# A change to a kernel

A Trainium2 kernel in Tile. Each change is traced through the code before it is run; then its result is given, and at the end why.

## The inputs

From the reference program:

~~~python
D_MODEL = 1024
BATCH = 1
SEQ = 256
DEPTH = 2
N_A = DEPTH // 2
N_B = DEPTH - N_A
CONV_W = 3
N_HEADS = 8
HEAD_DIM = D_MODEL // N_HEADS
BLOCK = 256
TOPK = 3
Q_CHUNK = 32
ROT_DIM = HEAD_DIM // 4
ROPE_THETA = 500000.0
MEM_LEN = 256
MEM_HEADS = 4
MEM_HEAD_DIM = D_MODEL // MEM_HEADS
D_FF = ((8 * D_MODEL + 3 * 256 - 1) // (3 * 256)) * 256
EPS = 1e-6
kernel_name = "yoco_shortconv_moba_hybrid"
_drawn_inputs = setup_inputs
def setup_inputs(seed: int = 0) -> dict:
    key = jax.random.key(seed)
    ks = jax.random.split(key, 24)
    f32 = jnp.float32
    def w(k, shape, fan_in):
        return jax.random.normal(k, shape, f32) * (fan_in ** -0.5)
    def gain(k, shape):
        return 1.0 + 0.02 * jax.random.normal(k, shape, f32)
    x = jax.random.normal(ks[0], (BATCH, SEQ, D_MODEL), f32)
    mem = jax.random.normal(ks[1], (BATCH, MEM_LEN, D_MODEL), f32)
    offset = jax.random.randint(ks[2], (BATCH, 1), 0, 8192, dtype=jnp.int32)
    positions = offset + jnp.arange(SEQ, dtype=jnp.int32)[None, :]
    return {
        "x": x,
        "mem": mem,
        "positions": positions,
        "norm_mix": gain(ks[3], (DEPTH, D_MODEL)),
        "norm_mem": gain(ks[4], (DEPTH, D_MODEL)),
        "norm_memkv": gain(ks[5], (DEPTH, D_MODEL)),
        "norm_ffn": gain(ks[6], (DEPTH, D_MODEL)),
        "norm_final": gain(ks[7], (D_MODEL,)),
        "conv_w_in": w(ks[8], (N_A, D_MODEL, 3 * D_MODEL), D_MODEL),
        "conv_w": w(ks[9], (N_A, CONV_W, D_MODEL), CONV_W),
        "conv_w_out": w(ks[10], (N_A, D_MODEL, D_MODEL), D_MODEL),
        "kv_norm": gain(ks[11], (D_MODEL,)),
        "w_kv": w(ks[12], (D_MODEL, 2 * D_MODEL), D_MODEL),
        "moba_w_q": w(ks[13], (N_B, D_MODEL, D_MODEL), D_MODEL),
        "moba_w_o": w(ks[14], (N_B, D_MODEL, D_MODEL), D_MODEL),
        "mem_w_q": w(ks[15], (DEPTH, D_MODEL, D_MODEL), D_MODEL),
        "mem_w_kv": w(ks[16], (DEPTH, D_MODEL, 2 * D_MODEL), D_MODEL),
        "mem_w_o": w(ks[17], (DEPTH, D_MODEL, D_MODEL), D_MODEL),
        "ffn_w_gu": w(ks[18], (DEPTH, D_MODEL, 2 * D_FF), D_MODEL),
        "ffn_w_down": w(ks[19], (DEPTH, D_FF, D_MODEL), D_FF),
    }
def setup_inputs(seed=0):
    import zlib
    import numpy as np
    out = dict(_drawn_inputs(seed))
    spreads = {}
    factors = {'norm_mem': 8.0, 'norm_memkv': 8.0, 'norm_ffn': 3.506, 'norm_final': 2.867, 'kv_norm': 8.0}
    for name, (base, spread) in spreads.items():
        noise = np.random.default_rng([zlib.crc32(name.encode()), seed]).standard_normal(out[name].shape)
        drawn = base * np.exp(spread * noise) if base else spread * noise
        out[name] = __import__('jax').numpy.asarray(drawn.astype(out[name].dtype))
    for name, factor in factors.items():
        out[name] = (out[name] * factor).astype(out[name].dtype)
    return out
~~~

## The kernel

This version passes the check below. Parts that the changes do not touch are left out, as marked.

~~~python
import math
from contextlib import ExitStack
import numpy as np
import concourse.bass as bass
import concourse.tile as tile
from concourse import mybir
from concourse._compat import with_exitstack
from concourse.masks import make_identity
F32 = mybir.dt.float32
F32R = mybir.dt.float32r
BF16 = mybir.dt.bfloat16
I32 = mybir.dt.int32
AF = mybir.ActivationFunctionType
OP = mybir.AluOpType
AX = mybir.AxisListType
P = 128
D = 1024
KD = D // P
T = 256
NH = 8
MH = 4
ROT = 32
HR = ROT // 2
DFF = 2816
NP = DFF // 256
EPS = 1e-6
MASKED = -1e30
LAG = 3
ROW_PAIRS = 2
RAWS = 5
WBUFS = 10
HALVES = 8
PAIRS = 4
SLACK = 100
COLD = 4700
HOLD = 300
AMPLE = 4
BANKWISE = 5
class Clock:
    COST = {"act": (50, 0.875), "dve": (67, 1.04), "pool": (460, 0.0)}
    def __init__(self):
        self.free = dict(pe=1300.0, act=0.0, dve=0.0, pool=0.0, dma=0.0)
        self.writes = {}
        self.last = 0.0
        self.table = None
    @property
    def now(self):
        return self.free["pe"]
    @staticmethod
    def span(ap):
        if ap.space == bass.MemoryType.PSUM:
            return ap.tensor.name, 0, 0
        return ap.tensor.name, ap.offset, ap.offset + sum(st * (n - 1) for st, n in ap.ap[1:])
    def ready(self, ap):
        name, a, b = self.span(ap)
        return max((t for c, d, t in self.writes.get(name, ()) if c <= b and a <= d), default=0.0)
    def note(self, engine, ns, outs, ins, latency=140):
        if engine == "pe" and self.now < COLD:
            ns *= 2
        start = max([self.free[engine]] + [self.ready(i) for i in ins])
        self.free[engine] = start + ns
        self.last = start + ns + latency
        for o in outs:
            name, a, b = self.span(o)
            kept = [w for w in self.writes.get(name, ()) if not (a <= w[0] and w[1] <= b)]
            self.writes[name] = kept + [(a, b, self.last)]
class Timed:
    def __init__(self, clock, name, engine):
        self.clock, self.name, self.engine = clock, name, engine
    def __getattr__(self, op):
# ... lines 71 to 85 left out
class Side:
    def __init__(self, clock, **free):
        self.clock = clock
        self.open = []
        self.free = free
        self.feed = None
    def start(self, gen):
        item = [0.0, gen, False, False, False]
        self.open.append(item)
        self.step(item, self.clock.last)
        return item
# ... lines 97 to 109 left out
    def poll(self):
        for item in sorted(self.open, key=lambda i: i[0]):
            if not item[2] and item[0] <= self.clock.now:
                self.step(item)
        soon = any(self.clock.now <= i[0] <= self.clock.now + HOLD for i in self.open)
        self.feed.pump(soon)
    def others(self, item=None):
        for other in list(self.open):
            if other is not item and not other[2]:
                self.step(other)
    def finish(self, item):
        while not item[2]:
            self.step(item)
            if not item[2] and item[4]:
                self.others(item)
    def hold(self, kind):
        while not self.free[kind]:
            yield 0
        self.free[kind] -= 1
    def grab(self, kind):
        while not self.free[kind]:
            self.others()
        self.free[kind] -= 1
    def give(self, kind):
        self.free[kind] += 1
class Feed:
    def __init__(self, clock, items, load, high, low):
        self.clock, self.items, self.load, self.high, self.low = clock, items, load, high, low
        self.loaded = self.highs = self.lows = self.taken = self.freed = 0
        self.raw, self.ready = {}, {}
        self.hooks = {}
    def load_to(self, n):
        while self.loaded < min(n, len(self.items)):
            for hook in self.hooks.pop(self.loaded, ()):
                hook()
            self.raw[self.loaded] = self.load(self.items[self.loaded])
            self.loaded += 1
    def next_high(self):
        n = self.highs
        assert n - self.freed < WBUFS
        self.clock.free["act"] = max(self.clock.free["act"], self.clock.now)
        self.load_to(n + 1)
        self.ready[n] = self.high(self.items[n], self.raw[n])
        self.highs += 1
    def next_low(self):
        n = self.lows
        self.low(self.items[n], self.raw.pop(n), *self.ready[n])
        self.lows += 1
        self.load_to(self.lows + RAWS)
    def pump(self, soon):
        if soon and self.lows - self.taken >= AMPLE:
            return
        now, free = self.clock.now, self.clock.free
        n = self.lows
        if n < self.highs and free["dve"] <= now + SLACK and self.clock.ready(self.ready[n][0]) <= now + SLACK:
            self.next_low()
        n = self.highs
        if n < self.loaded and n - self.freed < WBUFS and free["act"] <= now + SLACK:
            if self.clock.ready(self.raw[n]) <= now + SLACK:
                self.next_high()
    def split_next(self):
        self.next_high()
        self.next_low()
    def take(self, name):
        n = self.taken
        assert self.items[n]["name"] == name, (name, self.items[n]["name"])
        self.taken += 1
        while self.highs <= n:
            self.next_high()
        while self.lows <= n:
            self.next_low()
        return self.ready.pop(n)
    def free(self, n=1):
        self.freed += n
class Act:
    def __init__(self, side, units):
        self.side, self.units, self.jobs = side, units, {}
    def parts(self, k, c=slice(None)):
        return [self.units[k // 4][:, k % 4, r, c] for r in range(2)]
    def need(self, k, halves=(0, 1)):
        for h in halves:
            for key in ((h, k // 4), (h, ("head", k // 2))):
                for job in self.jobs.pop(key, ()):
                    self.side.finish(job)
    def add_job(self, h, g, job):
        self.jobs.setdefault((h, g), []).append(job)
@with_exitstack
# ... lines 197 to 202 left out
):
    nc = tc.nc
    inv_freq = [float(np.float32(500000.0 ** (-2.0 * i / ROT))) for i in range(HR)]
    const = ctx.enter_context(tc.tile_pool(name="const", bufs=1))
    raws = ctx.enter_context(tc.tile_pool(name="raws", bufs=RAWS))
    wts = ctx.enter_context(tc.tile_pool(name="wts", bufs=WBUFS))
    acts = ctx.enter_context(tc.tile_pool(name="acts", bufs=8))
    halves = ctx.enter_context(tc.tile_pool(name="halves", bufs=HALVES))
    gains = ctx.enter_context(tc.tile_pool(name="gains", bufs=1))
    small = ctx.enter_context(tc.tile_pool(name="small", bufs=4))
    pairs = ctx.enter_context(tc.tile_pool(name="pairs", bufs=PAIRS))
    feat = ctx.enter_context(tc.tile_pool(name="feat", bufs=2))
    ps_acc = ctx.enter_context(tc.tile_pool(name="ps_acc", bufs=4, space=bass.MemoryType.PSUM))
    ps_gu = ctx.enter_context(tc.tile_pool(name="ps_gu", bufs=2, space=bass.MemoryType.PSUM))
    ps_tp = ctx.enter_context(tc.tile_pool(name="ps_tp", bufs=2, space=bass.MemoryType.PSUM))
    ctx.enter_context(tc.manual_schedule())
    clock = Clock()
    vector, scalar, pool = (Timed(clock, n, e) for n, e in
                            (("dve", nc.vector), ("act", nc.scalar), ("pool", nc.gpsimd)))
    side = Side(clock, tp=2, gu=2, half=HALVES, pair=PAIRS)
    def acc_tile(name):
        return ps_acc.tile([P, 512], F32, tag="acc", name=name)
    def gu_tile(name):
        return ps_gu.tile([P, 2, T], F32, tag="gu", name=name)
    def tp_tile(name):
        return ps_tp.tile([P, 4, P], F32, tag="tp", name=name)
    def half_tile(name, shape=(P, 512)):
        side.grab("half")
        return held_half(name, shape)
    def held_half(name, shape=(P, 512)):
        return halves.tile(list(shape), F32, tag="half", name=name)
    def new_act(name):
        return Act(side, [acts.tile([P, 4, 2, T], F32R, tag="unit", name=f"{name}_{g}") for g in range(2)])
    def unit_f32(name, shape):
        return acts.tile(shape, F32, tag="unit", name=name)
    def tok(h):
        return slice(h * P, (h + 1) * P)
    def bank(b):
        return slice(b * 512, (b + 1) * 512)
    def mm(o, l, r, start, stop, ns):
        nc.tensor.matmul(o, l, r, start=start, stop=stop)
        clock.note("pe", ns, [o], [l, r], 200)
    def transpose(o, i):
        nc.tensor.transpose(o, i, ident[:i.shape[0], :i.shape[0]])
        clock.note("pe", 109, [o], [i], 200)
    def mm3(o, a, b, start, stop):
        ns = 0.4167 * math.prod(b[0].shape[1:]) + 2
        mm(o, a[0], b[1], start, False, ns)
        side.poll()
        mm(o, a[1], b[0], False, False, ns)
        side.poll()
        mm(o, a[0], b[0], False, stop, ns)
    def load(dst, src):
        nc.sync.dma_start(dst, src)
        clock.free["dma"] = max(clock.free["dma"], clock.now + 1100)
        clock.note("dma", 1.43 * math.prod(dst.shape[1:]), [dst], [], 900)
    def row_plan(name, w, c0, gain=None, pieces=1):
        return [dict(name=f"{name}_{k}", src=w[k * P:(k + 1) * P, c0:c0 + D], a=1, b=D,
                     gain=None if gain is None else (gain, k), pieces=pieces if k < 2 else 1) for k in range(KD)]
    def col_plan(name, w, c0):
        return [dict(name=f"{name}_{g}", src=w[g * 512:(g + 1) * 512, c0:c0 + T], a=4, b=T, gain=None, pieces=1)
                for g in range(2)]
    def load_chunk(it):
        raw = raws.tile([P, it["a"], it["b"]], F32, tag="raw", name=f"raw_{it['name']}")
        src = it["src"].rearrange("(a p) n -> p a n", p=P)
        n = it["b"] // it["pieces"]
        for i in range(it["pieces"]):
            load(raw[:, :, i * n:(i + 1) * n], src[:, :, i * n:(i + 1) * n])
        return raw
    def split(hi, lo, src):
        scalar.copy(hi, src)
        vector.tensor_sub(lo, src, hi)
    def chunk_pieces(it):
        n = it["b"] // it["pieces"]
        return [slice(i * n, (i + 1) * n) for i in range(it["pieces"])]
    def split_high(it, raw):
        hi = wts.tile([P, it["a"], it["b"]], F32R, tag="hi", name=f"hi_{it['name']}")
        lo = wts.tile([P, it["a"], it["b"]], F32R, tag="lo", name=f"lo_{it['name']}")
        for c in chunk_pieces(it):
            if it["gain"] is None:
                scalar.copy(hi[:, :, c], raw[:, :, c])
            else:
                scalar.activation(hi[:, :, c], raw[:, :, c], AF.Copy, scale=gain_col(*it["gain"]))
        return hi, lo
    def split_low(it, raw, hi, lo):
        for c in chunk_pieces(it):
            if it["gain"] is None:
                vector.tensor_sub(lo[:, :, c], raw[:, :, c], hi[:, :, c])
            else:
                vector.scalar_tensor_tensor(lo[:, :, c], raw[:, :, c], gain_col(*it["gain"]), hi[:, :, c],
                                            op0=OP.mult, op1=OP.subtract)
    def ffn_steps():
        steps, n = [], 0
        for jp in range(NP):
            steps.append(("gu", jp))
            while jp >= ROW_PAIRS and n < min(jp - 2, NP - LAG):
                steps.append(("down", n))
                n += 1
        return steps, list(range(n, NP))
    def ffn_plan(l):
        steps, last = ffn_steps()
        plan = []
        for kind, jp in steps + [("down", jp) for jp in last]:
            if kind == "gu":
                plan += col_plan(f"wg{l}_{jp}", ffn_w_gu[l], jp * T)
                plan += col_plan(f"wu{l}_{jp}", ffn_w_gu[l], DFF + jp * T)
            else:
                for k in (2 * jp, 2 * jp + 1):
                    plan.append(dict(name=f"wd{l}_{k}", src=ffn_w_down[l][k * P:(k + 1) * P, :], a=1, b=D,
                                     gain=None, pieces=1))
        return plan
    def q_plan(l):
        return [it for jp in range(4) for it in col_plan(f"mq{l}_{jp}", mem_w_q[l], jp * T)]
    plan = row_plan("memk0", mem_w_kv[0], 0, "memkv0", pieces=2)
# ... lines 317 to 325 left out
    feed = side.feed = Feed(clock, plan, load_chunk, split_high, split_low)
    def mm_rows(acc, act, k, h, w, b, start, stop):
        act.need(k, (h,))
        mm3(acc, act.parts(k, tok(h)), [r[:, 0, bank(b)] for r in w], start, stop)
        side.poll()
    def mm_cols(acc, act, w, j):
        for k in range(KD):
            act.need(k)
            x_both = act.units[k // 4][:, k % 4].rearrange("p r t -> p (r t)")
            hi, lo = (r[:, k % 4, j * P:(j + 1) * P] for r in w[k // 4])
            mm(acc.rearrange("p r t -> p (r t)"), hi, x_both, k == 0, False, 0.4167 * 2 * T + 2)
            side.poll()
            mm(acc[:, 0, :], lo, act.parts(k)[0], False, k == KD - 1, 0.4167 * T + 2)
            side.poll()
    def col_sum(acc, t):
        scalar.copy(t, acc[:, 1, :])
        yield
        vector.tensor_add(t, t, acc[:, 0, :])
        yield
    STRAIGHT = [(0, k, b) for k in range(KD) for b in range(2)] + \
        [(1, k, b) for k in range(BANKWISE) for b in range(2)] + \
        [(1, k, b) for b in range(2) for k in range(BANKWISE, KD)]
    LATE = [(0, k, b) for k in range(6) for b in range(2)] + [(1, k, b) for k in range(2) for b in range(2)] + \
        [(0, k, b) for k in (6, 7) for b in range(2)] + \
        [(1, k, b) for k in range(2, BANKWISE) for b in range(2)] + \
        [(1, k, b) for b in range(2) for k in range(BANKWISE, KD)]
    def proj_rows(act, name, done, order=STRAIGHT):
        chunks, accs = {}, {}
        for h, k, b in order:
            if (h, b) not in accs:
                accs[h, b] = acc_tile(f"acc_{name}_{h}_{b}")
            if k not in chunks:
                chunks[k] = feed.take(f"{name}_{k}")
            if h == 1 and b == 1:
                feed.free()
            mm_rows(accs[h, b], act, k, h, chunks[k], b, k == 0, k == KD - 1)
            if k == KD - 1:
                done(h, b, accs[h, b])
    def turn_parts(src, dst, h, g, gain=None):
        yield from side.hold("tp")
        pt = tp_tile("pt_h")
# ... lines 367 to 380 left out
    def split_steps(hi, lo, pt, kind="tp"):
        scalar.copy(hi, pt)
        yield
        vector.tensor_sub(lo, pt, hi)
        side.give(kind)
        yield
    def square_half(src, ss, b):
        junk = small.tile([P, 512], BF16, tag="junk", name="junk", bufs=2)
        scalar.activation(junk[:, :src.shape[1]], src, AF.Square, accum_out=ss[:, b:b + 1])
    def rstd_from(ss, rs):
        part = small.tile([P, 1], F32, tag="msp", name="msp")
        vector.tensor_scalar(part, ss[:, 0:1], 1.0 / D, EPS, op0=OP.mult, op1=OP.add)
        ms = small.tile([P, 1], F32, tag="ms", name="ms")
        vector.tensor_scalar(ms, ss[:, 1:2], 1.0 / D, part, op0=OP.mult, op1=OP.add)
        pool.tensor_tensor(rs, ms, neg_half, op=OP.pow)
    def load_gain(vec, name):
        g = gains.tile([P, D], F32, tag="gain", name=name)
        nc.sync.dma_start(g, bass.AP(tensor=vec.tensor, offset=vec.offset, ap=[[0, P], [1, D]]))
        return g
    def keep(dst, acc, scale, b):
        if b == 0:
            scalar.activation(dst, acc, AF.Copy, scale=scale)
        else:
            vector.tensor_scalar(dst, acc, scale, None, op0=OP.mult)
    ident = const.tile([P, P], F32, name="ident")
    make_identity(nc, ident)
    neg_half = const.tile([P, 1], F32, name="neg_half")
    nc.gpsimd.memset(neg_half, -0.5)
    ones = const.tile([P, P], F32, name="ones")
    nc.gpsimd.memset(ones, 1.0)
    m_rs = const.tile([P, 2], F32, name="m_rs")
    m_rsb = const.tile([P, T], F32, name="m_rsb")
    g_cols = const.tile([P, 2, 7 * KD], F32, name="g_cols")
    GAINS = {"memkv0": (0, 0), "memkv1": (0, 1), "mem0": (1, 0), "mem1": (1, 1), "kv": (1, 2), "mix1": (1, 3)}
    def gain_col(name, k):
        t, i = GAINS[name]
        return g_cols[:, t, i * KD + k:i * KD + k + 1]
    def load_mem(h):
        ms = []
        for b in range(2):
            m = half_tile(f"m_{h}_{b}")
            load(m, mem[0, tok(h), bank(b)])
            ms.append(m)
        return ms
    def load_rows(n, vecs, name):
        r = half_tile(name)
        at = 0
        for v in vecs:
            v = v.rearrange("a (j p) -> (a j) p", p=P) if len(v.shape) == 2 else v.rearrange("(j p) -> j p", p=P)
            nc.sync.dma_start(r[at:at + v.shape[0], :P], v)
            at += v.shape[0]
        return r[:at, :P]
    m0, m1 = [None, None], [None, None]
    def load_start(b):
        for h, m in enumerate((m0, m1)):
            m[b] = half_tile(f"m_{h}_{b}")
            load(m[b], mem[0, tok(h), bank(b)])
    load_start(0)
    g_rows0 = load_rows(16, [norm_memkv], "g_rows0")
    mT0 = new_act("mT0")
    feed.load_to(2)
    load_start(1)
    feed.load_to(RAWS)
    warm = acc_tile("warm")
    def warm_up(n):
        for _ in range(n):
            transpose(warm[:, :P], ident)
    warm_up(10)
    def cols_from_rows(t, rows):
        pt = tp_tile("pt_g")
        transpose(pt[:, 0, :rows.shape[0]], rows)
        vector.tensor_copy(g_cols[:, t, :rows.shape[0]], pt[:, 0, :rows.shape[0]])
    def start_transpose(i):
        h, g = divmod(i, 2)
        pt = tp_tile("pt_m")
        for j in range(4):
            transpose(pt[:, j, :], (m0, m1)[h][g][:, j * P:(j + 1) * P])
        return pt
    def start_split(i, pt):
        h, g = divmod(i, 2)
        u = mT0.units[g]
        split(u[:, :, 0, tok(h)], u[:, :, 1, tok(h)], pt)
# ... lines 463 to 471 left out
    def turn_rest():
        for i in (1, 3):
            while clock.ready(m0[1] if i == 1 else m1[1]) > clock.now:
                yield 100
            yield from turn_parts((m0, m1)[i // 2][1], mT0, i // 2, 1)
    rest_job = side.start(turn_rest())
    for h in range(2):
        mT0.add_job(h, 1, rest_job)
    def mem_rstd(ms, h):
        ss = small.tile([P, 2], F32, tag="ss", name="ss")
        for b in range(2):
            square_half(ms[b], ss, b)
        yield
        rstd_from(ss, m_rs[:, h:h + 1])
    def start_rstd():
        yield 9000
        yield from mem_rstd(m0, 0)
        yield
        yield from mem_rstd(m1, 1)
        side.finish(rest_job)
        for _ in range(4):
            side.give("half")
        yield 3000
        yield from side.hold("tp")
        pb = tp_tile("pb_rs")
        for h in range(2):
            diag = small.tile([P, P], F32, tag="diag", name="diag", bufs=1)
            vector.tensor_scalar(diag, ident, m_rs[:, h:h + 1], None, op0=OP.mult)
            yield
            mm(pb[:, h, :], ones, diag, True, True, 218)
            yield
        vector.tensor_copy(m_rsb, pb[:, :2, :].rearrange("p a b -> p (a b)"))
        side.give("tp")
    rstd_job = side.start(start_rstd())
    def mem_keys(name, mT, ready=None):
        kT = Act(side, [])
        accs = [acc_tile(f"acc_{name}_{b}") for b in range(4)]
        def bank_done(b, k_sb):
            vector.tensor_mul(k_sb, accs[b].rearrange("p (a t) -> p a t", a=2),
                                 m_rsb[:, None, :].to_broadcast([P, 2, T]))
            yield
            u, j0 = kT.units[b // 2], 2 * (b % 2)
            scalar.copy(u[:, j0:j0 + 2, 0, :], k_sb)
            yield
            vector.tensor_sub(u[:, j0:j0 + 2, 1, :], k_sb, u[:, j0:j0 + 2, 0, :])
            side.give("half")
        def step(k, w, j, passes=((0, 0), (0, 1), (1, 0))):
            acc = accs[j // 2][:, (j % 2) * T:(j % 2 + 1) * T]
            mT.need(k)
            x = mT.parts(k)
            for a, b in passes:
                mm(acc, w[a][:, 0, j * P:(j + 1) * P], x[b], k == a == b == 0 and j % 2 == 0,
                   k == KD - 1 and a == 1 and j % 2 == 1, 0.4167 * T + 2)
                side.poll()
        for k in range(KD - 2):
            w = feed.take(f"{name}_{k}")
            if k == 0:
                for j0 in (0, 4):
                    for one in ((0, 0), (0, 1), (1, 0)):
                        for j in range(j0, j0 + 4):
                            step(k, w, j, (one,))
                feed.free()
                continue
            for j in range(KD):
                if j == KD - 1:
                    feed.free()
                step(k, w, j)
        ws = [feed.take(f"{name}_{k}") for k in (KD - 2, KD - 1)]
        for b in range(4):
            for i in range(2):
                for j in (2 * b, 2 * b + 1):
                    step(KD - 2 + i, ws[i], j)
            if ready is not None:
                side.finish(ready)
            if b % 2 == 0:
                kT.units.append(acts.tile([P, 4, 2, T], F32R, tag="unit", name=f"{name}_u{b // 2}"))
            kT.add_job(b % 2, b // 2, side.start(bank_done(b, half_tile("k_sb", (P, 2, T)))))
        feed.free(2)
        return kT
    def mem_values(name, mT):
        vs = [acts.tile([P, 2, D], F32R, tag="unit", name=f"{name}_{h}") for h in range(2)]
        def keep_parts(h, b, acc):
            hi, lo = (vs[h][:, r, bank(b)] for r in range(2))
            scalar.activation(hi, acc, AF.Copy, scale=m_rs[:, h:h + 1])
            yield
            vector.scalar_tensor_tensor(lo, acc, m_rs[:, h:h + 1], hi, op0=OP.mult, op1=OP.subtract)
        jobs = []
        proj_rows(mT, name, lambda h, b, acc: jobs.append(side.start(keep_parts(h, b, acc))))
        return vs, jobs
    x_sb = const.tile([P, 2, D], F32, name="x_sb")
    stats, rstd = {}, {}
    def squares(h, b):
        if b == 0:
            stats[h] = small.tile([P, 2], F32, tag="ss", name="ss")
        square_half(x_sb[:, h, bank(b)], stats[h], b)
        if b == 1:
            yield
            rstd[h] = small.tile([P, 1], F32, tag="rs", name="rs")
            rstd_from(stats[h], rstd[h])
            yield
    class Plain:
        def __init__(self, name, gain=None):
            self.act = None
            self.name, self.gain = name, gain
        def fill(self, h, b):
            if self.act is None:
                self.act = new_act(self.name)
            def run():
                yield
                yield from turn_parts(x_sb[:, h, bank(b)], self.act, h, b, self.gain)
                yield from squares(h, b)
            self.act.add_job(h, b, side.start(run()))
    class Normed:
        def __init__(self, name, vec):
            self.act = None
            self.name, self.vec = name, vec
        def fill(self, h, b):
            if self.act is None:
                self.act = new_act(self.name)
                self.gain = load_gain(self.vec, f"g_{self.name}")
            if b == 0:
                self.first = side.start(self.square_first(h))
            else:
                job = side.start(self.run(h, self.first))
                for g in range(2):
                    self.act.add_job(h, g, job)
        def square_first(self, h):
            yield
            yield from squares(h, 0)
        def run(self, h, first):
# ... lines 602 to 612 left out
            for g in range(2):
                yield from turn_parts(hns[g], self.act, h, g)
                side.give("half")
    def residual(into):
        def done(h, b, acc):
            xs = x_sb[:, h, bank(b)]
            vector.tensor_add(xs, xs, acc)
            into.fill(h, b)
        return done
    in_mix = Normed("mix0", norm_mix[0])
    cs = const.tile([P, 2, 2, ROT], F32, name="cs")
    causal = const.tile([P, P], F32, name="causal")
    cw = const.tile([P, 3 * KD], F32, name="cw")
    def tables():
        nc.gpsimd.memset(causal, 0.0)
        nc.gpsimd.affine_select(out=causal, in_=causal, compare_op=OP.is_ge, fill=MASKED, base=0,
                                pattern=[[-1, P]], channel_multiplier=1)
        freq = const.tile([P, HR], F32, name="freq")
        for i in range(HR):
            nc.gpsimd.memset(freq[:, i:i + 1], inv_freq[i])
        g_rows1 = load_rows(32, [norm_mem, kv_norm, norm_mix[1]], "g_rows1")
        cw_rows = load_rows(3 * KD, [conv_w[0]], "cw_rows")
        pos_i = const.tile([P, 2], I32, name="pos_i")
        with nc.allow_non_contiguous_dma(reason="256 positions"):
            nc.sync.dma_start(pos_i, positions[0].rearrange("(h p) -> p h", p=P))
        yield 12000
        yield from side.hold("tp")
        pt = tp_tile("pt_c")
        transpose(pt[:, 0, :32], g_rows1)
        transpose(pt[:, 1, :3 * KD], cw_rows)
        side.give("half")
        side.give("half")
        yield
        vector.tensor_copy(g_cols[:, 1, :32], pt[:, 0, :32])
        vector.tensor_copy(cw, pt[:, 1, :3 * KD])
        side.give("tp")
        yield 25000
        pos_f = const.tile([P, 2], F32, name="pos_f")
        vector.tensor_copy(pos_f, pos_i)
        ang = const.tile([P, 2, HR], F32, name="ang")
        for h in range(2):
            vector.tensor_scalar(ang[:, h, :], freq, pos_f[:, h:h + 1], None, op0=OP.mult)
        turns = const.tile([P, 2, HR], F32, name="turns")
        magic = 1.5 * 2.0 ** 23
        vector.tensor_scalar(turns, ang, 1.0 / (2.0 * math.pi), magic, op0=OP.mult, op1=OP.add)
        yield
        vector.tensor_scalar(turns, turns, magic, None, op0=OP.subtract)
        rest = 2.0 * math.pi
        for bits in (5, 16, 24, 60):
            part = math.floor(rest * 2.0 ** bits) / 2.0 ** bits
            rest -= part
            vector.scalar_tensor_tensor(ang, turns, -part, ang, op0=OP.mult, op1=OP.add)
            yield
        lim = 3.1415925
        vector.tensor_scalar(ang, ang, lim, -lim, op0=OP.min, op1=OP.max)
        yield
        cosang = const.tile([P, 2, HR], F32, name="cosang")
        vector.scalar_tensor_tensor(cosang, ang, -1.0, ang, op0=OP.mult, op1=OP.max)
        vector.tensor_scalar(cosang, cosang, -1.0, math.pi / 2, op0=OP.mult, op1=OP.add)
        yield
        for i in range(2):
            scalar.activation(cs[:, :, 1, i * HR:(i + 1) * HR], ang, AF.Sin)
            scalar.activation(cs[:, :, 0, i * HR:(i + 1) * HR], cosang, AF.Sin)
        yield
    def start_x():
        for h in range(2):
            for b in range(2):
                load(x_sb[:, h, bank(b)], x[0, tok(h), bank(b)])
        def norm_x():
            while clock.ready(x_sb[:, 0, bank(0)]) > clock.now:
                yield 200
            for h in range(2):
                for b in range(2):
                    in_mix.fill(h, b)
                    yield 500
        x_job.append(side.start(norm_x()))
    x_job = []
    feed.hooks[6] = [start_x]
    feed.hooks[12] = [lambda: side.start(tables())]
    memk0 = mem_keys("memk0", mT0, rstd_job)
    def short_conv(act, into):
        yT = new_act("yT")
        def gate_sum(acc, c):
            yield from col_sum(acc, c)
            side.give("gu")
        def conv(j, acc, pieces, jobs):
            z, u = pieces
            yield from col_sum(acc, u)
            side.give("gu")
            side.finish(jobs[0])
            vector.tensor_mul(z, z, u)
            yield
            y = u
            scalar.activation(y, z, AF.Copy, scale=cw[:, 2 * KD + j:2 * KD + j + 1])
            yield
            for i in (1, 2):
                tap = cw[:, (2 - i) * KD + j:(2 - i) * KD + j + 1]
                vector.scalar_tensor_tensor(y[:, i:], z[:, :T - i], tap, y[:, i:], op0=OP.mult, op1=OP.add)
            yield
        def out_gate(j, acc, pieces, jobs):
            b = feat.tile([P, T], F32, tag="f2", name="b_sb")
            yield from col_sum(acc, b)
            side.finish(jobs[1])
            y = pieces[1]
            vector.tensor_mul(y, y, b)
            yield
            u = yT.units[j // 4]
            scalar.copy(u[:, j % 4, 0, :], y)
            yield
            vector.tensor_sub(u[:, j % 4, 1, :], y, u[:, j % 4, 0, :])
            yield
        for jp in range(4):
            wc, wu, wb = ([feed.take(f"{name}_{jp}_{g}") for g in range(2)] for name in ("wc", "wu", "wb"))
            for jj in range(2):
                j = 2 * jp + jj
                pieces = [feat.tile([P, T], F32, tag=f"f{i}", name=f"conv{i}") for i in range(2)]
                jobs = []
                for i, w in enumerate((wc, wu)):
                    side.grab("gu")
                    cu = gu_tile("cu")
                    mm_cols(cu, act, w, jj)
                    if jj:
                        feed.free(2)
                    jobs.append(side.start(gate_sum(cu, pieces[i]) if i == 0 else conv(j, cu, pieces, jobs)))
                pb = acc_tile("pb").rearrange("p (r t) -> p r t", r=2)
                mm_cols(pb, act, wb, jj)
                if jj:
                    feed.free(2)
                job = side.start(out_gate(j, pb, pieces, jobs))
                for h in range(2):
                    yT.add_job(h, j // 4, job)
        proj_rows(yT, "cout", residual(into))
    def softmax(s, p, scale, minus):
        mx = small.tile([P, 2], F32, tag="mx", name="mx")
        vector.tensor_reduce(mx, s, axis=AX.X, op=OP.max)
        nb = small.tile([P, 2], F32, tag="nb", name="nb")
# ... lines 749 to 753 left out
        sums = small.tile([P, 2], F32, tag="sums", name="sums")
# ... lines 755 to 760 left out
        ri = small.tile([P, 2], F32, tag="ri", name="ri")
# ... lines 762 to 765 left out
    def mem_attention(l, kT, values, src, into):
# ... lines 767 to 769 left out
        sc = small.tile([P, 2, 2], F32, tag="sc", name="sc", bufs=1)
        def scales():
            for h in range(2):
                for i, f in enumerate((1.0 / 16.0, -1.0 / 16.0)):
                    vector.tensor_scalar(sc[:, i, h:h + 1], rstd[h], f, None, op0=OP.mult)
            yield
        def q_part(acc, q, dt):
            t = feat.tile([P, T], F32, tag=f"f{dt}", name="q_sb")
            yield from col_sum(acc, t)
            scalar.copy(q[:, dt, 0, :], t)
            yield
            vector.tensor_sub(q[:, dt, 1, :], t, q[:, dt, 0, :])
            yield
        def attend(n, q, q_jobs):
# ... lines 784 to 806 left out
            pT = pairs.tile([P, 2, 2, T], F32R, tag="pair", name="pT")
            yield
            yield from split_steps(pT[:, :, 0, :], pT[:, :, 1, :], pt.rearrange("p (m h) t -> p m (h t)", m=2))
            for job in v_jobs:
                side.finish(job)
            yield from side.hold("tp")
            po = tp_tile("po").rearrange("p (d h) t -> p d (h t)", d=2)
            for dt in range(2):
# ... lines 815 to 819 left out
            yield
            u, j0 = oT.units[n // 2], 2 * (n % 2)
            yield from split_steps(u[:, j0:j0 + 2, 0, :], u[:, j0:j0 + 2, 1, :], po)
        for jp in range(4):
            w = [feed.take(f"mq{l}_{jp}_{g}") for g in range(2)]
            side.grab("pair")
            q = pairs.tile([P, 2, 2, T], F32R, tag="pair", name="q")
            q_jobs = []
            for dt in range(2):
                acc = acc_tile("q_acc").rearrange("p (r t) -> p r t", r=2)
                mm_cols(acc, act, w, dt)
                if jp == dt == 0:
                    side.start(scales())
                q_jobs.append(side.start(q_part(acc, q, dt)))
            feed.free(2)
            job = side.start(attend(jp, q, q_jobs))
            for h in range(2):
                oT.add_job(h, ("head", jp), job)
        proj_rows(oT, f"mo{l}", residual(into), LATE)
    def swiglu(l, src, done, fine_end=False):
        act = src.act
        guT = Act(side, [])
        def unit_of(j):
            if j // 4 == len(guT.units):
                guT.units.append(acts.tile([P, 4, 2, T], F32R, tag="unit", name=f"guT{l}_{j // 4}"))
            return guT.units[j // 4], j % 4
        def gu_w(jp):
            return [[feed.take(f"{name}{l}_{jp}_{g}") for g in range(2)] for name in ("wg", "wu")]
        def silu(src):
            sg = feat.tile([P, T], F32, tag="f0", name="sg")
            scalar.activation(sg, src, AF.Silu)
            return sg
        def times(sg, up):
            gg = feat.tile([P, T], F32, tag="f1", name="gg")
            vector.tensor_mul(gg, up, sg)
            return gg
# ... lines 856 to 865 left out
            def turn():
                sg = silu(gu[:, 0, :])
                yield
                gg = times(sg, gu[:, 1, :])
                side.give("gu")
                yield
                yield from side.hold("tp")
                pt = tp_tile("pt_g")
                for i in range(2):
                    transpose(pt[:, i, :], gg[:, i * P:(i + 1) * P])
                yield
                yield from split_steps(u[:, j0:j0 + 2, 0, tok(h)], u[:, j0:j0 + 2, 1, tok(h)], pt[:, :2, :])
            guT.add_job(h, jp // 2, side.start(turn()))
        def gate_up(jp):
            w = gu_w(jp)
            for jj in range(2):
                u, j = unit_of(2 * jp + jj)
                pieces = [feat.tile([P, T], F32, tag=f"f{i}", name=f"gu_sb{i}") for i in range(2)]
# ... lines 884 to 896 left out
        def gate_steps(gu, g):
            yield from col_sum(gu, g)
            side.give("gu")
            scalar.activation(g, g, AF.Silu)
            yield
        def up_steps(gu, pieces, gate, hi, lo):
            yield from col_sum(gu, pieces[1])
            side.give("gu")
            side.finish(gate)
            g, up = pieces
            vector.tensor_mul(up, up, g)
            yield
            scalar.copy(hi, up)
            yield
            vector.tensor_sub(lo, up, hi)
            yield
        def down_w(jp):
            return [feed.take(f"wd{l}_{2 * jp + i}") for i in range(2)]
        def down(jp, w, h, b, acc=None, c=(0, 512), first=0, end=NP - 1):
            for i in range(2):
                k = 2 * jp + i
                guT.need(k, (h,))
                mm3(accs[h][b][:, c[0]:c[1]] if acc is None else acc, guT.parts(k, tok(h)),
                    [r[:, 0, b * 512 + c[0]:b * 512 + c[1]] for r in w[i]],
                    k == 2 * first, k == 2 * end + 1)
                side.poll()
# ... lines 923 to 930 left out
        for kind, jp in steps[ROW_PAIRS:]:
            if kind == "gu":
                gate_up(jp)
            else:
                w = down_w(jp)
                for h in range(2):
                    for b in range(2):
                        if h == b == 1:
                            feed.free(2)
                        down(jp, w, h, b)
        ws = {jp: down_w(jp) for jp in last}
        for h in range(2):
            for b in range(2):
                if h == b == 1 and fine_end:
                    for jp in last:
                        down(jp, ws[jp], h, b, c=(0, T))
                    acc = accs[h][b]
                    done(h, b, acc[:, :T], (0, T))
                    xs = x_sb[:, h, D - T:]
                    vector.tensor_add(xs, xs, acc[:, T:])
# ... lines 951 to 961 left out
    def moba(src, into):
        act = src.act
        kT = unit_f32("kT", [P, NH, T])
# ... lines 965 to 968 left out
        def turned(dst, key):
            def turn(h, b, acc, r):
# ... lines 971 to 973 left out
                t = small.tile([P, 2, 4, ROT], F32, tag="rope", name="rope", bufs=1)
# ... lines 975 to 990 left out
                side.give("tp")
            def done(h, b, acc):
                turning[key, h, b] = side.start(turn(h, b, acc, half_tile("r")))
            return done
# ... lines 995 to 1037 left out
        mT1 = Act(side, [])
        def mem_bank(g):
            mT1.units.append(acts.tile([P, 4, 2, T], F32R, tag="unit", name=f"mT1_{g}"))
            def turn_mem(h):
                yield 2000 * h
                yield from turn_parts(m_rows[h][g], mT1, h, g)
                side.give("half")
            for h in range(2):
                mT1.add_job(h, g, side.start(turn_mem(h)))
        mem_bank(0)
        oT = new_act("oT_moba")
        def attend_all():
            yield 1500
            for h in range(2):
                for hp in range(4):
                    attending[h, hp] = side.start(attend(h, hp, oT))
                    yield 4000
        every = side.start(attend_all())
        v_jobs = {}
        def keep_v(h, b, acc):
            keep(v_sb[:, h, bank(b)], acc, rstd[h], b)
            v_jobs[h, b] = True
        proj_rows(act, "v1", keep_v)
        mem_bank(1)
        memk1 = mem_keys("memk1", mT1)
        side.finish(every)
        for job in attending.values():
            side.finish(job)
        proj_rows(oT, "o1", residual(into))
        return memk1, mT1
    fin = {}
    def finish(h, b, acc, c=(0, 512)):
        if not fin:
            fin["gain"] = load_gain(norm_final, "g_final")
        g = fin["gain"]
        cols = slice(b * 512 + c[0], b * 512 + c[1])
        end = cols.stop == D
        xs = x_sb[:, h, cols]
        vector.tensor_add(xs, xs, acc)
        junk = small.tile([P, 512], BF16, tag="junk", name="junk", bufs=2)
        sq = small.tile([P, 1], F32, tag="sq", name="sq")
        scalar.activation(junk[:, :xs.shape[1]], xs, AF.Square, accum_out=sq)
        ms = small.tile([P, 1], F32, tag="ms", name="ms")
        vector.tensor_scalar(ms, sq, 1.0 / D, EPS if b == 0 else fin["ms"], op0=OP.mult, op1=OP.add)
        fin["ms"] = ms
        if b == 0:
            fin["y"] = half_tile("y0")
            vector.tensor_mul(fin["y"], xs, g[:, cols])
        if end:
            rs = small.tile([P, 1], F32, tag="rs", name="rs")
            pool.tensor_tensor(rs, ms, neg_half, op=OP.pow)
            y0 = fin["y"]
            scalar.activation(y0, y0, AF.Copy, scale=rs)
            nc.scalar.dma_start(out[0, tok(h), bank(0)], y0)
            y1 = half_tile("y1")
            vector.scalar_tensor_tensor(y1, x_sb[:, h, bank(1)], rs, g[:, bank(1)], op0=OP.mult, op1=OP.mult)
            nc.sync.dma_start(out[0, tok(h), bank(1)], y1)
    in_mem0, in_mem1, in_moba = Plain("mem0", "mem0"), Plain("mem1", "mem1"), Plain("moba")
    in_ffn0, in_ffn1 = Normed("ffn0", norm_ffn[0]), Normed("ffn1", norm_ffn[1])
    side.finish(x_job[0])
    short_conv(in_mix.act, in_mem0)
    memv0 = mem_values("memv0", mT0)
    mem_attention(0, memk0, memv0, in_mem0, in_ffn0)
    swiglu(0, in_ffn0, residual(in_moba))
    memk1, mT1 = moba(in_moba, in_mem1)
    memv1 = mem_values("memv1", mT1)
    mem_attention(1, memk1, memv1, in_mem1, in_ffn1)
    swiglu(1, in_ffn1, finish, fine_end=True)
_INS = ["x", "mem", "positions", "norm_mix", "norm_mem", "norm_memkv", "norm_ffn", "norm_final",
        "conv_w_in", "conv_w", "conv_w_out", "kv_norm", "w_kv", "moba_w_q", "moba_w_o",
        "mem_w_q", "mem_w_kv", "mem_w_o", "ffn_w_gu", "ffn_w_down"]
def kernel(**inputs):
    import concourse.bacc as bacc
    from concourse.bass_utils import run_bass_kernel_spmd
    nc = bacc.Bacc("TRN2", target_bir_lowering=False, num_devices=1, dynamic_dma_scratch_size=1024)
    arrays, args = {}, []
    for name in _INS:
        a = np.ascontiguousarray(inputs[name])
        arrays[f"in_{name}_dram"] = a
        args.append(nc.dram_tensor(f"in_{name}_dram", a.shape, mybir.dt.from_np(a.dtype), kind="ExternalInput").ap())
    args.append(nc.dram_tensor("out_dram", (1, T, D), F32, kind="ExternalOutput").ap())
# ... lines 1119 to 1123 left out
~~~

## The check

Each version is built for the chip and then run in the instruction-level simulator with its race detector on. The run must end, and the outputs must be finite and agree with the reference within bounds. A version can fail by a data race, a semaphore race, a deadlock, NaN or inf, wrong values, a read of memory that it has not written, or a refusal by the build. The simulator fills memory that was never written with NaN and refuses most reads of bytes that still belong to an earlier tile. Tile gives a tile its slot at its first write; tiles of one tag take their slots in the order in which the code first writes them, while other ready work may be reordered; a deadlock over slots is found when the kernel is built. The race detector takes semaphore waits and drains, with what follows from them, as order. Queue order serves between TensorE's matmuls and transposes, except in the row-tile case below; on another engine it does not order a compute instruction's write after an earlier compute instruction's read, whatever the distance. It also counts as data races, when nothing orders them, two engines on one PSUM bank and 32-partition quadrant, reads included; two matmuls from different row tiles of one tiling mode into one bank and quadrant; and two Pool instructions in which different Q7 cores both read or both write the same 16 partitions, the cores being counted from each operand's start partition. A wait on an engine's compute instruction covers its earlier compute instructions. Most reads of SBUF or PSUM bytes last written under another tensor's name are refused, padding included.

## Change 1, to the kernel above

~~~diff
--- before.py
+++ after.py
@@ -138,8 +138,9 @@
         self.loaded = self.highs = self.lows = self.taken = self.freed = 0
         self.raw, self.ready = {}, {}
         self.hooks = {}
+        self.limit = 5
     def load_to(self, n):
-        while self.loaded < min(n, len(self.items)):
+        while self.loaded < min(n, self.limit, len(self.items)):
             for hook in self.hooks.pop(self.loaded, ()):
                 hook()
             self.raw[self.loaded] = self.load(self.items[self.loaded])
@@ -395,7 +396,7 @@
         pool.tensor_tensor(rs, ms, neg_half, op=OP.pow)
     def load_gain(vec, name):
         g = gains.tile([P, D], F32, tag="gain", name=name)
-        nc.sync.dma_start(g, bass.AP(tensor=vec.tensor, offset=vec.offset, ap=[[0, P], [1, D]]))
+        load(g, bass.AP(tensor=vec.tensor, offset=vec.offset, ap=[[0, P], [1, D]]))
         return g
     def keep(dst, acc, scale, b):
         if b == 0:
@@ -484,7 +485,7 @@
         yield
         rstd_from(ss, m_rs[:, h:h + 1])
     def start_rstd():
-        yield 9000
+        yield 17000
         yield from mem_rstd(m0, 0)
         yield
         yield from mem_rstd(m1, 1)
@@ -503,10 +504,13 @@
         vector.tensor_copy(m_rsb, pb[:, :2, :].rearrange("p a b -> p (a b)"))
         side.give("tp")
     rstd_job = side.start(start_rstd())
-    def mem_keys(name, mT, ready=None):
+    def mem_keys(name, mT, wait, ready=None):
         kT = Act(side, [])
         accs = [acc_tile(f"acc_{name}_{b}") for b in range(4)]
-        def bank_done(b, k_sb):
+        def bank_done(b):
+            yield wait[b]
+            yield from side.hold("half")
+            k_sb = held_half("k_sb", (P, 2, T))
             vector.tensor_mul(k_sb, accs[b].rearrange("p (a t) -> p a t", a=2),
                                  m_rsb[:, None, :].to_broadcast([P, 2, T]))
             yield
@@ -545,7 +549,7 @@
                 side.finish(ready)
             if b % 2 == 0:
                 kT.units.append(acts.tile([P, 4, 2, T], F32R, tag="unit", name=f"{name}_u{b // 2}"))
-            kT.add_job(b % 2, b // 2, side.start(bank_done(b, half_tile("k_sb", (P, 2, T)))))
+            kT.add_job(b % 2, b // 2, side.start(bank_done(b)))
         feed.free(2)
         return kT
     def mem_values(name, mT):
@@ -585,10 +589,11 @@
         def __init__(self, name, vec):
             self.act = None
             self.name, self.vec = name, vec
+        def load_gain(self):
+            self.gain = load_gain(self.vec, f"g_{self.name}")
         def fill(self, h, b):
             if self.act is None:
                 self.act = new_act(self.name)
-                self.gain = load_gain(self.vec, f"g_{self.name}")
             if b == 0:
                 self.first = side.start(self.square_first(h))
             else:
@@ -675,6 +680,7 @@
             scalar.activation(cs[:, :, 0, i * HR:(i + 1) * HR], cosang, AF.Sin)
         yield
     def start_x():
+        in_mix.load_gain()
         for h in range(2):
             for b in range(2):
                 load(x_sb[:, h, bank(b)], x[0, tok(h), bank(b)])
@@ -687,9 +693,11 @@
                     yield 500
         x_job.append(side.start(norm_x()))
     x_job = []
-    feed.hooks[6] = [start_x]
-    feed.hooks[12] = [lambda: side.start(tables())]
-    memk0 = mem_keys("memk0", mT0, rstd_job)
+    feed.hooks[5] = [start_x]
+    feed.hooks[15] = [lambda: side.start(tables())]
+    feed.limit = len(plan)
+    feed.load_to(feed.lows + RAWS)
+    memk0 = mem_keys("memk0", mT0, (1, 3000, 6000, 9000), rstd_job)
     def short_conv(act, into):
         yT = new_act("yT")
         def gate_sum(acc, c):
@@ -820,6 +828,7 @@
             yield
             u, j0 = oT.units[n // 2], 2 * (n % 2)
             yield from split_steps(u[:, j0:j0 + 2, 0, :], u[:, j0:j0 + 2, 1, :], po)
+        into.load_gain()
         for jp in range(4):
             w = [feed.take(f"mq{l}_{jp}_{g}") for g in range(2)]
             side.grab("pair")
@@ -836,7 +845,7 @@
             for h in range(2):
                 oT.add_job(h, ("head", jp), job)
         proj_rows(oT, f"mo{l}", residual(into), LATE)
-    def swiglu(l, src, done, fine_end=False):
+    def swiglu(l, src, done, fine_end=False, at_end=None):
         act = src.act
         guT = Act(side, [])
         def unit_of(j):
@@ -938,6 +947,8 @@
                         if h == b == 1:
                             feed.free(2)
                         down(jp, w, h, b)
+        if at_end is not None:
+            at_end()
         ws = {jp: down_w(jp) for jp in last}
         for h in range(2):
             for b in range(2):
@@ -1059,7 +1070,7 @@
             v_jobs[h, b] = True
         proj_rows(act, "v1", keep_v)
         mem_bank(1)
-        memk1 = mem_keys("memk1", mT1)
+        memk1 = mem_keys("memk1", mT1, (1, 1, 3000, 6000))
         side.finish(every)
         for job in attending.values():
             side.finish(job)
@@ -1067,8 +1078,6 @@
         return memk1, mT1
     fin = {}
     def finish(h, b, acc, c=(0, 512)):
-        if not fin:
-            fin["gain"] = load_gain(norm_final, "g_final")
         g = fin["gain"]
         cols = slice(b * 512 + c[0], b * 512 + c[1])
         end = cols.stop == D
@@ -1102,7 +1111,7 @@
     memk1, mT1 = moba(in_moba, in_mem1)
     memv1 = mem_values("memv1", mT1)
     mem_attention(1, memk1, memv1, in_mem1, in_ffn1)
-    swiglu(1, in_ffn1, finish, fine_end=True)
+    swiglu(1, in_ffn1, finish, fine_end=True, at_end=lambda: fin.update(gain=load_gain(norm_final, "g_final")))
 _INS = ["x", "mem", "positions", "norm_mix", "norm_mem", "norm_memkv", "norm_ffn", "norm_final",
         "conv_w_in", "conv_w", "conv_w_out", "kv_norm", "w_kv", "moba_w_q", "moba_w_o",
         "mem_w_q", "mem_w_kv", "mem_w_o", "ffn_w_gu", "ffn_w_down"]
~~~

### Trace

1. The hunks, in diff order.
 - `Feed.limit = 5`, and `load_to` stops at it: raw loads and hooks.
 - `load_gain` uses `load(...)`: the same DMA, now entered in `clock`; tag `gain`, one slot.
 - `start_rstd` waits 17000 instead of 9000: four `half` slots and `m_rs` come later.
 - `mem_keys` takes `wait`; `bank_done` waits, holds a `half`, then writes `k_sb`: tags `half`, `acc`, `unit`.
 - `Normed.load_gain` leaves `fill`; it is called in `start_x`, and in `mem_attention` as `into.load_gain()`.
 - Hooks move from 6 and 12 to 5 and 15; `limit` is lifted just before memk0.
 - `swiglu` gains `at_end`, which loads the final gain; `finish` no longer loads it.
 - memk1 waits `(1, 1, 3000, 6000)`.

2. Loading limit. Before the lift, `feed.load_to(2)` and `feed.load_to(RAWS)` load items 0 to 4. Could hook 5 fire before `start_x` is registered? `min(n, self.limit, ...)` keeps `loaded` at 5, and the hook is set before `feed.limit = len(plan)`. Could a split want item 5 in the gap? Pump requires `n < self.loaded`. Part of the start code is left out, so its split count is not visible; five items are loaded there. After the lift, `load_to(lows + RAWS)` catches up, and every `next_low` repeats it. With `lows` at 0 it loads nothing, and the first low loads item 5. Each new raw load then follows a low that has read the oldest of five raws.

3. Names in `Normed`. Does the method `load_gain` call itself? A class scope is not visible inside its methods, so `load_gain(self.vec, ...)` resolves to the outer function. `load` accepts whole tiles already (`load(m, ...)`), and `prod(g.shape[1:])` is 1024. The source is still the zero-step broadcast of a DRAM vector, and a DMA source may repeat.

4. Who writes the gain before its reader? mix0: `start_x` loads it before `norm_x` starts. ffn0 and ffn1: `into.load_gain()` precedes `proj_rows(..., residual(into), LATE)`, the only caller of their `fill`, and `into` is `Normed` in both `mem_attention` calls. `short_conv` and `moba` receive `Plain`, whose gain is a name. The final gain: `at_end` runs after the loop over `steps[ROW_PAIRS:]`; `finish` is called only in the closing bank loop.

5. The single gain slot. A new gain waits for the old one's readers. mix0's readers lie in runs that `mm_cols` finishes through `act.need(k)` in `short_conv`, before ffn0's load. ffn0's are finished in swiglu 0, and ffn1's in the gate and up work before `at_end`. No load on the sync queue waits for a reader emitted behind it.

6. `half` slots, eight counted. The four m tiles are given back only after both `mem_rstd` and `side.finish(rest_job)`. The 17000 delay does not let `m_rsb` slip: `side.finish(ready)` in `mem_keys` completes the job before the first `bank_done` starts. `tables` grabs two halves; if none is free, `others()` steps the open jobs, including `start_rstd`. `bank_done` holds one half at a time per bank and gives it after its last read, and with m released all four can be served.

7. `acc` slots at memk0. Can a later accumulator be written before the delayed read of an old one is emitted? Each bank's four steps cost about 1.3 us. With memk0 ending at E, the jobs fall due near E-3.9, E+0.4, E+4.7 and E+9. `pb` of j = 0 follows two `mm_cols` of 2.6 us each, at E+5.2: bank 0 is free. The next `pb` is near E+13, when all four have been read. `mm_cols` polls after every matmul.

8. `acc` at memk1. `proj_rows(oT, "o1")` needs two accumulators at once and two more about 10.3 us later. Banks 0 and 1 wait 1 and start 3.9 and 2.6 us before the end, with polls after. Banks 2 and 3 fall due near E+1.7 and E+6, before the second pair. The remaining question is a free half; `attend` and much of `moba` are left out. mem halves are given by `turn_mem`, which `mT.need(k)` finishes before the last banks. No printed line leaves these starved.

9. `unit` slots. First writes of memk units are later than before, never earlier. At memk0: mT0 2, mix0 2, keys 2, yT 2 make eight; `mem0` is written only after mix0's last matmul. At memk1 the next new pair is written after half of o1, behind bank 2's write.

10. `tables` later: who writes `cw` before `conv` reads it? The hook fires when `loaded` is 15, thus when `lows` reaches 11; taking `wu_0_1`, item 11, forces that before any conv matmul, so the job has certainly started. The copy into `cw` follows `yield 12000`. The read in `conv` comes after two `mm_cols`, 5.2 us, and three dependent steps. No line calls `finish` on `tables`, so this order rests on the clock. A rough model puts item 10's low near 28 us and the copy near 40; memk0 ends near 31 and the read falls at about 38 to 40.

11. That margin is too close to settle. The timing code in `step` is left out, as are the norm's `run` and part of `turn_parts`; both PE time and the split queue shift it. Splits pumped into ACT and DVE delay `conv`, and `others()` steps `tables` early when a `grab` or a job being finished waits for a buffer. Failure is possible, not shown.

12. PSUM and operand legality. `bank_done` keeps the same VectorE multiply with one PSUM input; nothing new reaches PSUM from GpSimd or DMA. Semaphores remain Tile's.

13. Weighing. Slots, gains and hook order close on printed lines. The riskiest access is the `cw` read in `conv`, whose closing line is `yield 12000` behind hook 15, by time only. If it fell early, it would be a read of unwritten memory; a starved `bank_done` at memk1 would be a slot deadlock. Neither follows from the printed code, so the forecast is a pass with real doubt.

Verdict before the run: it passes the check (chance of passing: 62 in 100).

### Result

The version read memory that it had not written, or went out of bounds.

~~~text
RuntimeError: Attempt to read data for sbuf tensor cw_172 (id: 29) accessed memory that's uninitialized
~~~

## Trying a fix

Steps 10 and 11 found it: `cw_172` is `cw`, read in `conv` before the copy in `tables`, started by hook 15, was emitted. A repair must finish that job before any reader starts. Outside the generators, no nested finish waits on a running job.

~~~diff
--- before.py
+++ after.py
@@ -695,5 +695,6 @@
     x_job = []
     feed.hooks[5] = [start_x]
-    feed.hooks[15] = [lambda: side.start(tables())]
+    table_job = []
+    feed.hooks[15] = [lambda: table_job.append(side.start(tables()))]
     feed.limit = len(plan)
     feed.load_to(feed.lows + RAWS)
@@ -742,4 +743,6 @@
                     if jj:
                         feed.free(2)
+                    if i:
+                        side.finish(table_job[0])
                     jobs.append(side.start(gate_sum(cu, pieces[i]) if i == 0 else conv(j, cu, pieces, jobs)))
                 pb = acc_tile("pb").rearrange("p (r t) -> p r t", r=2)
~~~

Taking `wu_0_1` brings `lows` to at least 11, so item 15 is loaded and `table_job` filled before the new line. The finish emits the copies into `g_cols` and `cw`, then the angles, before `conv` starts. No slot is added, and `tp` holders of the start and of mix0 have ended by then. Left are the memk1 waits and half slots, hidden so far by this failure, and the left-out `step`. Chance of passing: 84 in 100.

The patched version passed the check.

The run confirms that the copy into `cw` now precedes the read and that no second fault stops this check; the patched version was not run on a chip. The patch cures the fault, but emits the angle work early too, giving up what was left of the spacing of `yield 12000` and `yield 25000`. "must finish that job before any reader starts" is too strong: the copy need only precede the read inside `conv`. `cs` is now covered too. "hidden so far by this failure" is too broad as well: a deadlock over slots would have stopped the build, which the failing version had already passed.

## Why change 1 failed

Emission order decides: a read waits only for a writer emitted before it, and a finish fixes that order, which a delay does not. Before the change no finish stood here either; hook 12, with loading due at `lows` 8 instead of 11, favoured the copy. The fault would be real on a chip too: Tile derives waits from access history as instructions are traced, so the early read scales by stale bytes.

The trace in hindsight. Step 10 found the place and step 13 let it go. Step 10 states "No line calls `finish` on `tables`, so this order rests on the clock", then puts the copy "near 40" and the read "at about 38 to 40". Those numbers put the read first or level, yet step 13 forecasts a pass and names `yield 12000` as the closing line. A delay in the writer closes nothing; it pushes the write later. Step 13 also says that slots "close on printed lines", but the order of the `acc` slots in steps 7 and 8 rests on modelled times, and step 8 itself leaves the free half to left-out lines.

The printed code already leaned the other way: the hook went from 12 to 15, three chunks later, with the delay kept, while `conv` finishes only `jobs[0]`.

The other suspicion, a starved `bank_done` at memk1, did not appear: a deadlock over slots is found at the build, and the failing version was built and ran as far as the read of `cw`. The patched version leaves the changed `mem_keys` as it is and passes. The recounts in steps 7 and 8, about 1.3 us a bank and 10.3 us for half of o1, hold.

To carry over. When a change moves a background job later or a reader of its output earlier, look before each first reader for a line that forces the write to be emitted, such as a `finish` on that job; if only a modelled clock orders them and the estimate leaves no margin, take the unwritten read as the likelier result.
